# A change to a kernel

A Trainium2 kernel in raw Bass. Each change is traced through the code before it is run; then its result is given, and at the end why.

## The inputs

From the reference program:

~~~python
D_MODEL = 1024
BATCH = 1
SEQ = 1024
DEPTH = 2
CHUNK = 64
Q_BLOCK = 128
RMS_EPS = 1e-6
ROPE_BASE = 10000.0
RET_HEADS = 8
RET_QK_DIM = D_MODEL // RET_HEADS
RET_V_DIM = 2 * RET_QK_DIM
RET_QK_WIDTH = RET_HEADS * RET_QK_DIM
RET_WIDTH = RET_HEADS * RET_V_DIM
RET_IN = 2 * RET_QK_WIDTH + 2 * RET_WIDTH
MLA_HEADS = 8
MLA_NOPE = 128
MLA_ROPE = 64
MLA_V = 128
MLA_WIDTH = MLA_HEADS * MLA_V
Q_LORA = 384
KV_LORA = 256
MLA_IN = Q_LORA + MLA_WIDTH
DEPTH_2 = 1
N_MIXERS = 2
D_FF = 4 * D_MODEL
EPS = 1e-6
GLA_HEADS = 4
GLA_DK = D_MODEL // 2
GLA_DV = D_MODEL
GLA_HEAD_K = GLA_DK // GLA_HEADS
GLA_HEAD_V = GLA_DV // GLA_HEADS
GLA_GATE_RANK = 16
GLA_GATE_NORM = 16.0
GLA_CHUNK = 64
GLA_IN = 2 * GLA_DK + 2 * GLA_DV + GLA_GATE_RANK
FOX_HEADS = 16
FOX_HEAD_DIM = D_MODEL // FOX_HEADS
FOX_BLOCK = 128
FOX_IN = 3 * D_MODEL + FOX_HEADS + D_MODEL
_drawn_inputs = setup_inputs
def setup_inputs(seed=0):
    out = dict(first_inputs(seed))
    for name, value in second_inputs(seed + 1).items():
        if name != "x":
            out[name + "_2"] = value
    return out
def setup_inputs(seed=0):
    import zlib
    import numpy as np
    out = dict(_drawn_inputs(seed))
    spreads = {}
    factors = {'g_kv': 3.085,
     'g_kv_lat': 2.745,
     'g_pre_b': 2.803,
     'g_q_lat': 4.146,
     'g_post_b': 4.077,
     'l0_b_gk_2': 3.667,
     'l0_g_onorm_2': 9.0,
     'l0_norm_ffn_2': 3.868}
    for name, (base, spread) in spreads.items():
        noise = np.random.default_rng([zlib.crc32(name.encode()), seed]).standard_normal(out[name].shape)
        drawn = base * np.exp(spread * noise) if base else spread * noise
        out[name] = __import__('jax').numpy.asarray(drawn.astype(out[name].dtype))
    for name, factor in factors.items():
        out[name] = (out[name] * factor).astype(out[name].dtype)
    return out
~~~

## The kernel

This version passes the check below. Parts that the changes do not touch are left out, as marked.

~~~python
import math
import collections
import functools
import itertools
from contextlib import ExitStack
import concourse.bass as bass
import numpy as np
from concourse import mybir
F32 = mybir.dt.float32
F32R = mybir.dt.float32r
BF16 = mybir.dt.bfloat16
U32 = mybir.dt.uint32
# ... lines 13 to 16 left out
P = 128
SEQ = 1024
DM = 1024
NT = SEQ // P
KT = DM // P
HALF = 512
EPS = 1e-6
RET_HEADS = 8
RQK = DM // RET_HEADS
RV = 2 * RQK
RET_CHUNK = 64
RET_W = RET_HEADS * RV
# ... lines 29 to 34 left out
GV = 256
# ... lines 36 to 39 left out
def shape_constants():
# ... lines 41 to 54 left out
    log_g = np.log(1.0 - np.exp2(-5.0 - np.arange(RET_HEADS, dtype=np.float64)))
# ... lines 56 to 67 left out
    out["ret_carry"] = np.broadcast_to(np.exp(log_g * P)[None, :], (P, RET_HEADS)).astype(f).copy()
# ... lines 69 to 71 left out
def retention_chunks(w):
    w = w.reshape(DM, -1)
    q, k = (w[:, i * DM:(i + 1) * DM].reshape(DM, RET_HEADS, 2, RQK // 2) for i in range(2))
    v = w[:, 2 * DM:2 * DM + RET_W].reshape(DM, RET_HEADS, RV)
# ... lines 76 to 78 left out
    both = np.concatenate([heads[:, 0:3], gate[:, 0:1], heads[:, 3:6], gate[:, 1:2], heads[:, 6:8], gate[:, 2:4]], axis=1).reshape(DM, -1)
# ... lines 80 to 108 left out
def retention_and_latents(nc, block, held, held_heads, place, x, x_blocks, gain_in, w_chunks, gated, silu_a, heads_a, scale_a, w, gain, g_post, x_next, g_kv, g_pre,
# ... lines 110 to 114 left out
    KB = 1024
    GATES = RET_W // HALF
    CHUNKS = GATES + RET_HEADS
    HEAD_CHUNKS = (0, 1, 2, 4, 5, 6, 8, 9)
    GATE_CHUNKS = (3, 7, 10, 11)
    FINAL = CHUNKS - 1
# ... lines 121 to 124 left out
    with ExitStack() as ctx:
        def bank(name):
            return ctx.enter_context(nc.psum_tensor(name, [P, HALF], F32))
        sems, heads_sems = [], []
        def sem(name):
            sems.append(held.enter_context(nc.semaphore(name)))
            return sems[-1]
        def heads_sem(name):
            heads_sems.append(held_heads.enter_context(nc.semaphore("ra_" + name)))
# ... lines 134 to 160 left out
        Rl = place("ra_Rl", [P, RV], F32R, 190 * KB)
        decay = place("ra_decay", [P, 2, P], F32, 191 * KB)
        vh = place("ra_vh", [P, 2, RV], F32R, 192 * KB)
        vl = place("ra_vl", [P, 2, RV], F32R, 194 * KB)
        kzh = place("ra_kzh", [P, 2, RQK], F32R, 196 * KB)
# ... lines 166 to 172 stand in the diff
        Rh = place("ra_Rh", [P, RV], F32R, 203 * KB)
        oS = place("ra_oS", [P, 4, RV], F32, 204 * KB)
        SMALL = 212 * KB
        xi = place("ra_xi", [P, RET_HEADS], F32, SMALL)
        zeta = place("ra_zeta", [P, RET_HEADS], F32, SMALL + 32)
        carry = place("ra_carry", [P, RET_HEADS], F32, SMALL + 64)
# ... lines 179 to 184 left out
        xrms = place("ra_rx", [P, 2, NT], F32, SMALL + 288)
        zr = place("ra_zr", [P, RET_HEADS, NT], F32, SMALL + 352)
# ... lines 187 to 194 left out
        FIRST = [(c, p) for p in ORDERS[0] for c in range(2)] + [(c, p) for c in range(2, CHUNKS) for p in ORDERS[1]]
        PLACE = {key: n for n, key in enumerate(FIRST)}
        SNAPS = {key: 2 * n for n, key in enumerate(key for key in FIRST if key[1] in (0, 3, 4, 6))}
# ... lines 198 to 202 left out
        T_PLACE.update({(c, k): 4 * c + k for c in range(2, CHUNKS) for k in (T1, T2, T3, T4)})
# ... lines 204 to 227 left out
        LAST = RET_HEADS * NT
        OPENING, CLOSING = 2 * SLOTS + 8, CHUNKS * SLOTS - 4
        SCORES_AT = [OPENING + (CLOSING - OPENING) * s // (LAST - 1) for s in range(LAST)]
# ... lines 231 to 276 left out
        def pairs_of(stack, names):
            return [stack.enter_context(nc.psum_tensor("ra_" + n, [P, 2, HALF], F32)) for n in names]
        with ExitStack() as products:
            pair0, pair2, pair1, pair3 = pairs_of(products, ("even_ps", "apart_ps", "first_ps", "odd_ps"))
        with ExitStack() as core:
# ... lines 282 to 288 stand in the diff
        kv_ps1, cq_ps1 = bank("la_kv_ps1"), bank("la_cq_ps1")
        T_ps = [bank("la_T_ps0"), bank("la_T_ps1")]
        x_ps = ctx.enter_context(nc.psum_tensor("la_x_ps", [P, 2, HALF], F32))
        kv_ps = [bank("la_kv_ps0"), kv_ps1]
        cq_ps = [bank("la_cq_ps0"), cq_ps1]
# ... lines 294 to 321 left out
        decay_in = [heads_sem("decay_in0"), heads_sem("decay_in1")]
        scale_out, scale_in = ([heads_sem(f"scale_{way}{i}") for i in range(2)] for way in ("out", "in"))
        odd_out = [heads_sem(f"odd_out{i}") for i in range(4)]
        c_out = [heads_sem(f"c_out{i}") for i in range(4)]
        tile_in = [heads_sem(f"tile_in{i}") for i in range(4)]
        g_out = [heads_sem(f"g_out{t}") for t in range(NT)]
        (xu_done, xl_set, xg_done, xs_done, t_done, wh_done, wl_done, f_mm, snap_done, add_done, gm_done, post_done,
         turn_part, turn_done, odd_part, odd_turned, scaled_done, xss_done, xrms_part, xrms_done, zr_done,
         s_mm, attend_mm, vh_done, qh_done, kzl_done, vl_done, ql_done, sT_part, sTh_done, sT_done,
         R_part, Rh_done, R_done, o_copied, bn_part, mv_done, rstd_part, rstd_done, w0_upper, w0_lower, G_done) = (
            heads_sem(n) for n in (
                "xu_done xl_set xg_done xs_done t_done wh_done wl_done f_mm snap_done add_done gm_done post_done "
                "turn_part turn_done odd_part odd_turned scaled_done ss_done xrms_part xrms_done zr_done "
                "s_mm attend_mm vh_done qh_done kzl_done vl_done ql_done sT_part sTh_done sT_done "
# ... lines 336 to 344 stand in the diff
        TAIL = KW + LAG
        ROWS_AT = {(FINAL, 9): (0,), (FINAL, 10): (1,), (FINAL, 11): (2,), (FINAL, 12): (3,), (FINAL, 13): (4,), (CHUNKS, 0): (5,),
                   (CHUNKS, 1): (6,), (CHUNKS, 2): (7,), (CHUNKS, 4): (8, 9), (CHUNKS, 5): (10,), (CHUNKS, 7): (11,),
                   (CHUNKS, 8): (12,), (CHUNKS, 10): (13,), (CHUNKS, 11): (14,), (CHUNKS, 12): (15,)}
        def row_upper(act, kt):
            act.wait_ge(row_in[kt % 8], 16 * (kt // 8 + 1))
            act.activation(wh[kt][:, :], raw_rows[kt][:, :], ACT.Copy, scale=gain[:, kt:kt + 1]).then_inc(rows_h, 1)
        def row_lower(dve, kt):
            dve.wait_ge(rows_h, kt + 1)
            dve.scalar_tensor_tensor(wl[kt][:, :], raw_rows[kt][:, :], gain[:, kt:kt + 1], wh[kt][:, :].bitcast(F32),
                                     ALU.mult, ALU.subtract).then_inc(rows_l, 1)
        def gates_of(t, q):
# ... lines 357 to 364 stand in the diff
            if t < 2:
                dve.wait_ge(sg_first_in[t][q // 3], 16)
            else:
                dve.wait_ge(sg_in[q], 16 * (t - 1))
            dve.tensor_tensor(gates_of(t, q), g_bank(t, q)[:, :].rearrange("p (k n) -> p k n", k=4), gates_of(t, q),
                              ALU.mult).then_inc(prod_done, 1)
        def g_upper(act, t, q):
# ... lines 372 to 375 left out
            if t < 2 and q == 0:
                act.wait_ge(f_mm, 2 * PLACE[FINAL, 0] + 2)
            act.activation(gh[:, t % 2, 4 * q:4 * q + 4, :], gates_of(t, q), ACT.Copy).then_inc(gh_done, 1)
        def g_lower(pool, t, q):
            pool.wait_ge(gh_done, G_PLACE[t, q] + 1)
            if t < 2 and q == 0:
                pool.wait_ge(f_mm, 2 * PLACE[FINAL, 1] + 2)
            pool.tensor_tensor(gl[:, t % 2, 4 * q:4 * q + 4, :], gates_of(t, q), gh[:, t % 2, 4 * q:4 * q + 4, :].bitcast(F32),
                               ALU.subtract).then_inc(gl_done, 1)
        def turn(eng, h, half, n, buffer, part, done):
# ... lines 386 to 390 left out
            else:
                eng.wait_ge(snap_done, SNAPS[c, 6] + 2)
# ... lines 393 to 423 left out
        def _(sp):
# ... lines 425 to 448 left out
            def load_scale(half):
# ... lines 450 to 452 left out
                with nc.allow_non_contiguous_dma("one value of each token"):
                    sp.dma_start(scale_a[:, at].rearrange("a (t p) -> p (a t)", p=P), xrms[:, 1, tiles]).then_inc(scale_out[half], 16)
# ... lines 455 to 460 left out
            def load_decay(h):
                if h < 2:
                    sp.wait_ge(odd_turned, 2)
                else:
                    sp.wait_ge(sT_part, NT * (h - 1))
                sp.dma_start(decay[:, h % 2:h % 2 + 1, :], con["ret_decay"][:, h:h + 1, :]).then_inc(decay_in[h % 2], 16)
# ... lines 467 to 485 left out
            def load_tile(h, t):
# ... lines 487 to 493 left out
                if s >= 4:
                    sp.wait_ge(ql_done, s - 3)
                    sp.wait_ge(s_mm, s - 3)
                sp.dma_start(tile(t), heads_a[h, :, :, t * P:(t + 1) * P].rearrange("a p n -> p a n")).then_inc(tile_in[t % 4], 16)
            def store_output(h, t):
                sp.wait_ge(G_done, h * NT + t + 1)
                sp.dma_start(gated[t * P:(t + 1) * P, h * RV:(h + 1) * RV], oS[:, t % 4, :]).then_inc(g_out[t], 16)
            def load_row(kt):
                if kt < 8:
                    sp.wait_ge(f_mm, 2 * PLACE[FINAL, (3, 4, 2, 5)[kt // 2]] + 2)
                elif kt < 11 or kt == 15:
                    sp.wait_ge(f_mm, 2 * PLACE[FINAL, 5 if kt < 11 else 6] + 2)
                elif kt == 12:
                    wait_stored(sp, C22, FINAL)
                    wait_stored(sp, C12, FINAL)
                elif kt == 11:
# ... lines 510 to 515 left out
            def load_first_g(t):
                if t == 0:
                    sp.wait_ge(turn_done, 2 * (RET_HEADS - 1))
                else:
                    sp.wait_ge(wl_done, PLACE[FINAL, 2] + 1)
                sp.wait_ge(g_out[t], 16 * RET_HEADS)
# ... lines 522 to 524 left out
            def load_first_gates(t, rest):
                at = slice(3 * NQ, KW) if rest else slice(0, 3 * NQ)
                for place_of in (C11, C12):
                    wait_stored(sp, place_of, FINAL if rest else FINAL - 1)
                if not rest:
                    sp.wait_ge(wl_done, PLACE[FINAL, 6 if t else 5] + 1)
                    if t:
                        sp.wait_ge(t_done, T_PLACE[FINAL, T4])
                sp.dma_start(first_sg[t][:, at, :], gate_tiles(t)[:, at, :]).then_inc(sg_first_in[t][rest], 16)
            def core(c, slot):
# ... lines 535 to 538 left out
                if (at := tile_at(c, slot)) and at[1] == 1 and 1 <= at[0] < RET_HEADS - 1:
# ... lines 540 to 556 left out
            for dst, name in ((xi, "ret_xi"), (zeta, "ret_zeta"), (carry, "ret_carry")):
# ... lines 558 to 582 left out
            for c in range(2, CHUNKS):
                own = HEAD_CHUNKS.index(c) if c in HEAD_CHUNKS else None
                last = HEAD_CHUNKS.index(c - 1) if c - 1 in HEAD_CHUNKS else None
                for slot in range(SLOTS):
                    core(c, slot)
# ... lines 588 to 592 left out
                    elif c > 2:
# ... lines 594 to 597 left out
                    if c < FINAL and slot in (1, 4, 8, 10):
# ... lines 599 to 609 left out
                    if c == FINAL:
# ... lines 611 to 627 left out
            store_gates(FINAL, C12)
# ... lines 629 to 632 left out
            for slot in range(STORE):
                core(CHUNKS, slot)
            load_row(11)
            load_row(12)
            store_gates(FINAL, C21)
            sp.wait_ge(g_out[2], 16 * RET_HEADS)
            sp.dma_start(gin[:, :, :], gated[2 * P:3 * P, :].rearrange("p (k n) -> p k n", n=P)).then_inc(g_in[0], 16)
            for q in range(NQ):
                if q == 0:
                    wait_stored(sp, C11, FINAL)
                    wait_stored(sp, C21, FINAL)
# ... lines 644 to 648 left out
        def _(sp):
            def load_g(t):
                sp.wait_ge(gT_mm, G_PLACE[t - 1, NQ - 1] + 1)
                sp.wait_ge(g_out[t], 16 * RET_HEADS)
# ... lines 653 to 668 left out
            def load_x(t):
                sp.wait_ge(x_out[t % 2], 16 * (t // 2 + 1))
                if t < 2:
                    sp.wait_ge(ql_done, LAST)
                    sp.wait_ge(s_mm, LAST)
# ... lines 674 to 676 left out
            def load_piece(n):
# ... lines 678 to 681 left out
                elif n >= 3 * KT:
# ... lines 683 to 691 left out
            sp.wait_ge(attend_mm, LAST)
            sp.wait_ge(R_done, (NT - 1) * RET_HEADS)
# ... lines 694 to 730 left out
        def _(act):
# ... lines 732 to 754 left out
            def snap(c, p, j):
# ... lines 756 to 763 left out
                act.activation(formed_of(c)[place_of][:, j, :], chain(c)[:, j, :], ACT.Copy).then_inc(snap_done, 1)
# ... lines 765 to 771 left out
            def scores_step(h, t):
# ... lines 773 to 778 left out
                    act.wait_ge(wl_done, PLACE[1, 5] + 1)
                if s >= 2:
                    act.wait_ge(attend_mm, s - 1)
                act.wait_ge(tile_in[t % 4], 16 * (2 * h + t // 4 + 1))
                act.activation(qh[:, u, :], tile(t)[:, 0, :], ACT.Copy).then_inc(qh_done, 1)
                act.wait_ge(sT_part, s + 1)
# ... lines 785 to 796 stand in the diff
                        wait_stored(act, place_of, 1)
                if s >= 4:
                    act.wait_ge(g_out[(t + 4) % NT], 16 * (h if t < 4 else h + 1))
                act.activation(oS[:, t % 4, :], ok_ps[:, 0:RV], ACT.Copy, scale=xi[:, h:h + 1]).then_inc(o_copied, 1)
            def normalize(h, t):
                act.wait_ge(rstd_done, h * NT + t + 1)
                act.activation(oS[:, t % 4, :], oS[:, t % 4, :], ACT.Identity, scale=rstd[:, t, 1:2], bias=shift[:, t:t + 1]).then_inc(G_done, 1)
            def core(c, slot):
# ... lines 805 to 810 left out
                for at in PRODUCT_AT.get((c, slot), ()):
# ... lines 812 to 824 left out
            for n, (c, p) in enumerate(FIRST):
# ... lines 826 to 856 left out
                for j in range(2):
# ... lines 858 to 860 left out
                    core(c, slot)
# ... lines 862 to 871 left out
            for slot in range(TAIL):
                core(CHUNKS, slot)
                if slot == 0:
                    gates(FINAL, 2)
                if slot == 1:
                    gates(FINAL, 3)
# ... lines 878 to 957 left out
        def _(pool):
            def sum_of(c, k):
# ... lines 960 to 971 left out
                elif k == T3:
# ... lines 973 to 976 left out
                elif k == T2:
# ... lines 978 to 984 left out
            def rms_x(t):
                pool.wait_ge(xss_done, t + 1)
                i = ROWS[t]
                pool.tensor_scalar(xrms[:, 0, i:i + 1], xss[:, t:t + 1], 1.0 / DM, EPS, ALU.mult, ALU.add).then_inc(xrms_part, 1)
                pool.wait_ge(xrms_part, t + 1)
                pool.tensor_tensor(xrms[:, 1, i:i + 1], xrms[:, 0, i:i + 1], neghalf[:], ALU.pow).then_inc(xrms_done, 1)
            def scale_gates(c, order):
# ... lines 992 to 994 left out
                if place_of == C12:
                    pool.wait_ge(snap_done, SNAPS[c, 6] + 2)
# ... lines 997 to 1040 left out
            for c in range(2, CHUNKS + 1):
                head = HEAD_CHUNKS.index(c) if c in HEAD_CHUNKS else None
                for slot in range(SLOTS if c < CHUNKS else TAIL):
                    if slot == 0 and c - 1 in GATE_CHUNKS:
                        scale_gates(c - 1, 3)
                    if slot == 2 and c < CHUNKS:
# ... lines 1047 to 1049 left out
                    if c < CHUNKS:
                        if slot == 4 and head is None:
                            scale_gates(c, 0)
                        if slot == 6 and c < FINAL:
                            sum_of(c + 1, T1)
                        if slot == 9 and c < FINAL:
# ... lines 1056 to 1058 left out
                        if slot == 11 and c < FINAL:
# ... lines 1060 to 1062 left out
                    for at in PRODUCT_AT.get((c, slot), ()):
                        g_lower(pool, *at)
        @block.gpsimd
        def _(pool):
# ... lines 1067 to 1085 left out
            def rotate_key(t):
                H = MROPE // 2
# ... lines 1088 to 1116 left out
        def _(dve):
# ... lines 1118 to 1143 left out
            def add(c, kind, j):
                place_of, base, product_ = {1: (C11, 0, 1), 2: (C22, 4, 2), 5: (C21, 3, 5)}[kind]
                dst = formed_of(c)[place_of][:, j, :]
                dve.wait_ge(snap_done, SNAPS[c, base] + j + 1)
# ... lines 1148 to 1162 left out
                turn(dve, 1, half, 1 - half, turned_buffers[1], odd_part, odd_turned)
            def scores_step(h, t):
                s, u = h * NT + t, t % 2
                dve.wait_ge(s_mm, s + 1)
                if t == 0:
# ... lines 1168 to 1174 stand in the diff
                dve.wait_ge(vh_done, s + 1)
                if t < NT - 1:
                    dve.scalar_tensor_tensor(kzl[:, u, :], ts_ps[u][:, 0:P], zr[:, h, t:t + 1], kzh[:, u, :].bitcast(F32),
# ... lines 1178 to 1184 stand in the diff
                if t < NT - 1:
# ... lines 1186 to 1197 stand in the diff
                dve.wait_ge(bn_part, s + 1)
                if h:
                    dve.wait_ge(G_done, s - NT + 1)
                dve.bn_aggr(mv[:, t, :], bn[:, :]).then_inc(mv_done, 1)
            def core(c, slot):
# ... lines 1203 to 1206 left out
                for at in PRODUCT_AT.get((c, slot), ()):
# ... lines 1208 to 1217 left out
            for n, (c, p) in enumerate(FIRST):
# ... lines 1219 to 1244 left out
                if n == 11:
                    dve.wait_ge(xrms_done, NT)
                    dve.wait_ge(tables_in, 80)
                    dve.tensor_tensor(zr[:, :, :], xrms[:, 1:2, :].broadcast_to([P, RET_HEADS, NT]),
                                      zeta[:, :].rearrange("p (h n) -> p h n", n=1).broadcast_to([P, RET_HEADS, NT]),
# ... lines 1250 to 1257 left out
                for j in range(2):
                    if added(c, p):
                        add(c, added(c, p), j)
                    core(c, 2 * at + j)
            for slot in range(TAIL):
                core(CHUNKS, slot)
# ... lines 1264 to 1347 left out
        def _(pe):
            def x_ready(c, p, kt):
# ... lines 1350 to 1353 left out
                elif kt % 2 == 0:
                    pe.wait_ge(xl_set, {3: 12, 4: 14, 6: 16, 5: 18}[p] + kt // 2 + 1)
            def bank_ready(c, p, j):
                if p == 0 and c >= 2:
                    pe.wait_ge(snap_done, SNAPS[before(c), 6] + j + 1)
                elif p == 1 and c >= 2:
                    pe.wait_ge(add_done, ADDS[before(c), 5] + j + 1)
                elif p == 2:
                    pe.wait_ge(add_done, ADDS[c, 1] + j + 1)
                elif p in (3, 4, 6):
                    pe.wait_ge(snap_done, SNAPS[c, {3: 0, 4: 3, 6: 4}[p]] + j + 1)
                elif p == 5:
# ... lines 1366 to 1384 left out
            def scores_step(h, t):
                s, u = h * NT + t, t % 2
                if s == 0:
                    pe.wait_ge(ident_in, 16)
                    pe.wait_ge(add_done, ADDS[1, 5] + 2)
# ... lines 1390 to 1396 stand in the diff
            def three(out, high, low, start, stop):
                (ah, bh), (al, bl) = high, low
                pe.matmul(out, al, bh, start=start, stop=False)
                pe.matmul(out, ah, bl, start=False, stop=False)
                return pe.matmul(out, ah, bh, start=False, stop=stop)
            def attend_step(h, t):
                s, u = h * NT + t, t % 2
                if s == 0:
                    pe.wait_ge(snap_done, SNAPS[1, 6] + 2)
                pe.wait_ge(sT_done, s + 1)
                pe.wait_ge(vl_done, s + 1)
                pe.wait_ge(o_copied, s)
                if t == 0:
                    pe.wait_ge(R_part, (NT - 1) * h)
                o = ok_ps[:, 0:RV]
                last = three(o, (sTh[:, u, :], vh[:, u, :]), (sTl[:, u, :], vl[:, u, :]), True, t == 0)
                if t:
                    pe.wait_ge(ql_done, s + 1)
                    pe.wait_ge(R_done, states(h, t))
                    last = three(o, (qh[:, u, :], Rh[:, :]), (ql[:, u, :], Rl[:, :]), False, True)
                if t < NT - 1:
                    pe.wait_ge(kzl_done, states(h, t) + 1)
# ... lines 1419 to 1429 stand in the diff
                else:
                    pe.wait_ge(prod_done, {(1, 0): 1, (1, 2): 2, (0, 3): 3, (1, 3): 4}[t, q])
                pe.wait_ge(first_in[t], 16)
                for k in range(4):
                    last = pe.transpose(g_bank(t, q)[:, k * P:(k + 1) * P], first_gin[t][:, 4 * q + k, :], ident[:])
                last.then_inc(gT_mm, 1)
            def core(c, slot):
# ... lines 1437 to 1440 left out
                for at in EARLY.get((c, slot), ()):
                    transpose_first(*at)
            def close(t, kt):
# ... lines 1444 to 1446 left out
                if kt == 0:
                    if t == 0:
                        pe.wait_ge(snap_done, SNAPS[FINAL, 6] + 2)
                    else:
                        pe.wait_ge(add_done, ADDS[FINAL, 5] + 2)
# ... lines 1452 to 1460 left out
            for c, p in FIRST:
                for j in range(2):
                    project(c, p, j)
                    core(c, 2 * at_of(c, p) + j)
            for slot in range(TAIL):
# ... lines 1466 to 1469 left out
                core(CHUNKS, slot)
# ... lines 1471 to 1578 left out
Attended = collections.namedtuple("Attended", "last j_mm s_mm exp_done v_mm g_done g_out qrT_mm cleared twice_in vl_done")
def attention(place, sems, banks, kv, cq, spare, gains, w_head, silu_gate, con, ident, staging, gated, la, retired):
# ... lines 1581 to 1583 left out
    H = MLA_HEADS
    KB = 1024
# ... lines 1586 to 1612 left out
    vh, vl = (w[:, 4:8, :].rearrange("p (u a) (b n) -> p u (a b) n", u=2, n=P) for w in spare)
# ... lines 1614 to 1624 left out
    (mask_done, wh_done, wl_done, vh_done, vl_done, rh_done, rl_done, j_mm, jh_done, jl_done, s_mm, max_done,
     exp_done, inv_done, prob_done, T_mm, Th_done, Tl_done, v_mm, g_done) = (
        sem(n) for n in ("mask_done wh_done wl_done vh_done vl_done rh_done rl_done j_mm jh_done jl_done s_mm max_done "
# ... lines 1628 to 1641 left out
    FIRST = (0, 2, 1, 3)
# ... lines 1643 to 1708 left out
    def scalar(act, meanwhile):
# ... lines 1710 to 1717 left out
        def v_upper(h, slot):
            wait_alone(act)
            act.activation(vh[:, slot, :, :], v[:, :, ds(h * MV, MV)], ACT.Copy).then_inc(vh_done, 1)
# ... lines 1721 to 1819 left out
    def v_lower(eng, h, slot):
        eng.wait_ge(vh_done, h + 1)
        eng.tensor_tensor(vl[:, slot, :, :], v[:, :, ds(h * MV, MV)], vh[:, slot, :, :].bitcast(F32),
                          ALU.subtract).then_inc(vl_done, 1)
# ... lines 1824 to 1867 left out
    def vector(dve, meanwhile):
# ... lines 1869 to 1876 left out
        def maximum(h, i):
            dve.wait_ge(s_mm, NT * h + i + 1)
# ... lines 1879 to 1945 left out
    def tensor(pe, meanwhile):
# ... lines 1947 to 1966 left out
        def scores(h, i, u, older):
# ... lines 1968 to 1984 left out
            last.then_inc(s_mm, 1)
# ... lines 1986 to 1994 left out
        def values(h, j, slot):
            pe.wait_ge(Tl_done, last_group(h, 2 * j + 1) + 1)
            if j == 0:
                pe.wait_ge(vl_done, h + 1)
            else:
                pe.wait_ge(g_done, 4 * h + j)
            for k in range(2 * j + 2):
                a = P if k == 2 * j + 1 else 0
                last = three(v_ps[:, a:2 * P], ((vh[:, slot, k, :], vl[:, slot, k, :]), (pth[:, k, a:], ptl[:, k, a:])),
# ... lines 2004 to 2067 left out
    return (Attended(sg[:, (H - 1) % 2, :], j_mm, s_mm, exp_done, v_mm, g_done, g_out, qrT_mm, cleared, twice_in, vl_done),
# ... lines 2069 to 2087 left out
Heads = collections.namedtuple("Heads", "sr pieces wl_done z_mm exp_done g_out attend_mm qk_mm b_done mul_done vr_mm qk_copied "
                                        "silu_done mask_done R_done G_done score_mm")
Opening = collections.namedtuple("Opening", "meanwhile programs split wl_done y_mm y_done xl_done x_out attended")
Closing = collections.namedtuple("Closing", "meanwhile programs split wl_done y_mm y_done xa_done xv_done xs_done xn_done xT_mm x_out cleared")
def gla_heads(place, sems, banks, xT, gain, w_qk, w_vr, w_low, w_up, b_gk, masks, which, ident, neghalf, staging, arrived, gated, wb):
    KB = 1024
# ... lines 2094 to 2135 left out
    R = place("gl_R", [P, GV], F32, 196 * KB)
# ... lines 2137 to 2147 left out
    (ones_set, low_w_high, low_w_done, low_mm, low_high_done, low_done, up_high_done, up_done, wh_done, wl_done, z_mm, mn_done, d_done, e_done, ln_done, la_done, b_done, sub_done, exp_done,
     mul_done, qk_mm, qk_copied, vr_mm, silu_done, score_mm, part_done, mask_done, attend_mm, R_done,
     o_copied, sq_done, mo_done, ro_done, G_done) = (sem(n) for n in (
        "ones_set low_w_high low_w_done low_mm low_high_done low_done up_high_done up_done wh_done wl_done z_mm mn_done d_done e_done ln_done la_done b_done sub_done exp_done "
        "mul_done qk_mm qk_copied vr_mm silu_done score_mm part_done mask_done attend_mm R_done "
        "o_copied sq_done mo_done ro_done G_done").split())
    H = GLA_HEADS
    LAST = H * NT
# ... lines 2156 to 2259 left out
    def scalar(act, meanwhile):
# ... lines 2261 to 2285 left out
        def evacuate(s, h, t, older):
            act.wait_ge(vr_mm, s + 1)
            if older or t >= 4:
                act.wait_ge(attend_mm, s - 3)
# ... lines 2290 to 2293 left out
        def output(s, t, older):
            act.wait_ge(attend_mm, s + 1)
# ... lines 2296 to 2345 left out
        for s in range(LAST - 3, LAST):
            output(s, s % NT, 1)
            meanwhile(act, s - LAST + NT + 3)
# ... lines 2349 to 2391 left out
    def vector(dve, meanwhile):
# ... lines 2393 to 2399 left out
        def split_gates(h, only=None):
# ... lines 2401 to 2419 left out
        def exponents(h, c, older):
            dve.wait_ge(b_done, c + 1 if type(h) is int and h == 0 else h + 2)
            if older:
                dve.wait_ge(attend_mm, (h - 1) * NT + BT * c + BT)
# ... lines 2424 to 2464 left out
        def carry_state(s, t, older):
            dve.wait_ge(attend_mm, s + 1)
            if t == 0:
                dve.tensor_copy(R[:, :], k_ps[:, 0:GV]).then_inc(R_done, 1)
            else:
                dve.wait_ge(R_done, s)
                dve.scalar_tensor_tensor(R[:, :], R[:, :], last_decay[:, t:t + 1], k_ps[:, 0:GV],
                                         ALU.mult, ALU.add).then_inc(R_done, 1)
# ... lines 2473 to 2477 left out
        def gather_weights(s, older):
            dve.wait_ge(score_mm, s + 1)
            if older:
                dve.wait_ge(attend_mm, s)
# ... lines 2482 to 2552 left out
        for s in range(LAST, LAST + 4):
            if s < LAST + 3:
                carry_state(s - 3, s % NT + NT - 3, 1)
            gate(s - 4, s % NT + NT - 4)
            if s < LAST + 2:
                gather_weights(s - 2, 1)
            meanwhile(dve, s - LAST + NT)
    def tensor(pe, meanwhile):
# ... lines 2561 to 2577 left out
        def gates(h, only=None):
# ... lines 2579 to 2604 left out
        def attend(s, t, older):
            c, at = t // BT, slice(t % BT * P, (t % BT + 1) * P)
            pe.wait_ge(mask_done, s + 1)
            if older:
                pe.wait_ge(o_copied, s)
                pe.wait_ge(R_done, s)
            pe.matmul(o_ps[:, 0:GV], aT[:, :], v[:, t % 4, :], start=True, stop=(t == 0))
            if t:
                pe.matmul(o_ps[:, 0:GV], lv_rest[c][:, 0, at], R[:, :], start=False, stop=True)
            pe.matmul(k_ps[:, 0:GV], kt_[:, :], v[:, t % 4, :], start=True, stop=True).then_inc(attend_mm, 1)
# ... lines 2615 to 2662 left out
        for s in range(LAST, LAST + 3):
            meanwhile(pe, s - LAST + NT)
            attend(s - 3, s % NT + NT - 3, 1)
            if s < LAST + 2:
                scores(s - 2, H - 1, s % NT + NT - 2, 1)
    return (Heads(sr, PIECES * H, wl_done, z_mm, exp_done, g_out, attend_mm, qk_mm, b_done, mul_done, vr_mm, qk_copied,
                  silu_done, mask_done, R_done, G_done, score_mm),
            (sync, scalar, gpsimd, vector, tensor), (sync_early, scalar_early, gpsimd_early, vector_early))
def attention_closing(place, sems, banks, xT, w, x, g_post, ident, neghalf, staging, arrived, x_next, gated, at):
    KB = 1024
# ... lines 2673 to 2688 left out
    SMALL = 198 * KB + 512
# ... lines 2690 to 2708 left out
    def row_loaded(eng, kt):
        if kt < 2:
            eng.wait_ge(raw_in[kt], 16)
        elif kt < 6:
# ... lines 2713 to 2727 left out
    def sync_meanwhile(sp, opening):
        if opening:
# ... lines 2730 to 2736 left out
            sp.wait_ge(at.vl_done, MLA_HEADS)
# ... lines 2738 to 2757 left out
    def w_upper(act, kt):
# ... lines 2759 to 2761 left out
        if kt == 5:
            act.wait_ge(at.s_mm, NT * MLA_HEADS)
# ... lines 2764 to 2941 left out
    KB = 1024
# ... lines 2943 to 2948 left out
def gla_closing(place, sems, banks, xf, w, gain, x, g_ffn, ident, neghalf, staging, arrived, x_next, gated, gl, wb, retired):
    KB = 1024
# ... lines 2951 to 2967 left out
    SMALL = 198 * KB + 512 + 192
# ... lines 2969 to 2984 left out
    def load_g(sp, t):
        if t == 0:
            sp.wait_ge(gl.z_mm, GLA_HEADS + 1)
        elif t == 1:
# ... lines 2989 to 2994 left out
    def load_res(sp, t):
        if t < 2:
            sp.wait_ge(gl.attend_mm, GLA_HEADS * NT)
# ... lines 2998 to 3043 left out
    def g_upper(act, t, half):
        act.wait_ge(gT_mm, 2 * t + half + 1)
        if half == 0:
            if t < 2:
                act.wait_ge(gl.attend_mm, (GLA_HEADS - 1) * NT + NT // 2)
# ... lines 3049 to 3219 left out
    def transpose_x(pe, t, half):
# ... lines 3221 to 3223 left out
        if t == 0:
            pe.wait_ge(gl.R_done, GLA_HEADS * NT)
        elif t % 2:
# ... lines 3227 to 3229 left out
        elif half == 0:
# ... lines 3231 to 3236 left out
    def multiply(pe, t, kt):
        if kt == 0:
            if t == 0:
                pe.wait_ge(gl.silu_done, GLA_HEADS * NT)
            elif t == 1:
# ... lines 3242 to 3275 left out
def feed_forward(place, sems, banks, x, xf, w1, w2, g_final, neghalf, staging, hidden, out, gl, wc):
    KB = 1024
# ... lines 3278 to 3308 left out
    SMALL = 198 * KB
# ... lines 3310 to 3316 left out
    (final_in, out_done, t_done, wh_done, wl_done, f_mm, snap_done, add_done, c_done, formed_done, sh_done, sl_done, s4_done,
     th_done, ph_done, qh_done, pl_done, ql_done, p_mm, ev_done, late_h, late_l,
     y_mm, y_added, fin_done, ss_done, ms_done, rms_done) = (
        sem(n) for n in ("final_in out_done t_done wh_done wl_done f_mm snap_done add_done c_done formed_done sh_done sl_done "
                         "s4_done th_done ph_done qh_done pl_done ql_done p_mm ev_done late_h late_l "
# ... lines 3322 to 3324 left out
    FIRST = [(c, p) for p in range(2) for c in range(2)]
    FIRST = sorted(FIRST) + [(c, p) for c in range(2) for p in range(2, PRODUCTS)]
# ... lines 3327 to 3339 left out
    UNITS = [(g, p, c) for g, chunks in enumerate(GROUPS) for p in range(PRODUCTS) for c in chunks]
    LAST = len(UNITS)
# ... lines 3342 to 3360 left out
    def load_first(sp, c, blk):
        if c == 0:
            if blk in (B11, B21):
                sp.wait_ge(wc.wl_done, 7 + blk // 2)
            elif blk == B12:
# ... lines 3366 to 3369 left out
        elif c == 1:
            if blk == B11:
                sp.wait_ge(wc.y_done, NT)
            elif blk == B21:
# ... lines 3374 to 3389 left out
    def load_second(sp, c):
        if c >= 4:
            sp.wait_ge(ql_done, AT[6, c - 4] + 1)
        elif c == 0:
            sp.wait_ge(wl_done, PRODUCTS * END)
        elif c == 1:
# ... lines 3396 to 3470 left out
    def second_upper(act, n):
# ... lines 3472 to 3479 left out
        act.activation(slots[n % 3][2][:, :, :], second(c, p), ACT.Copy).then_inc(qh_done, 1)
# ... lines 3481 to 3493 left out
    def snap(act, c, p, j):
# ... lines 3495 to 3500 left out
        act.activation(formed[blk][:, j, :], chain(c)[:, j, :], ACT.Copy).then_inc(snap_done, 1)
# ... lines 3502 to 3507 left out
    def scalar(act):
# ... lines 3509 to 3534 left out
        for n in range(LAST):
            if n + 2 < len(UNITS):
                second_upper(act, n + 2)
            if n >= LAST - 4:
                late_upper(act, n - (LAST - 4))
# ... lines 3540 to 3576 left out
    def second_sum(pool, kind, c):
        w, one, two = w_raw[c % 4], v1[c % 2], v2[c % 2]
        if kind == "1":
            if c < 2:
                pool.wait_ge(wl_done, PRODUCTS * END + 5)
            else:
                pool.wait_ge(ql_done, AT[4, c - 2] + 1)
# ... lines 3584 to 3589 left out
        elif kind == "2":
            if c >= 2:
                pool.wait_ge(ql_done, AT[3, c - 2] + 1)
            pool.tensor_tensor(two[:, :, :], w[B22], one[:, :, :], ALU.subtract).then_inc(th_done, 1)
        else:
            pool.wait_ge(ql_done, AT[1, c] + 1)
# ... lines 3596 to 3632 left out
    def add_square(dve, c, p):
        form, of, at, snapped = {1: (A11, apart(c), 1, 0), 4: (A22, pair2, 2, 4), 5: (S3, pair2, 5, 2)}[p]
        dst = formed[form]
        for j in range(2):
            dve.wait_ge(snap_done, 8 * c + snapped + j + 1)
# ... lines 3638 to 3652 left out
    def last_hidden(dve, c):
        dve.wait_ge(snap_done, 8 * c + 8)
# ... lines 3655 to 3663 left out
    def second_lower(dve, n, side):
# ... lines 3665 to 3667 left out
        dve.wait_ge((ph_done, qh_done)[side], n + 1)
        dve.tensor_tensor(lower[:, :, :], src, upper[:, :, :].bitcast(F32), ALU.subtract).then_inc((pl_done, ql_done)[side], 1)
# ... lines 3670 to 3677 left out
        back, earlier = BEFORE[p]
# ... lines 3679 to 3684 left out
    def vector(dve):
# ... lines 3686 to 3722 left out
        for n in range(LAST):
# ... lines 3724 to 3731 left out
        evict(dve, LAST - 1, 1)
# ... lines 3733 to 3757 left out
    def tensor(pe):
        def inner(c, p):
# ... lines 3760 to 3774 left out
            for j in range(2):
                if p in (3, 4, 6):
                    pe.wait_ge(snap_done, 8 * c + {3: 0, 4: 2, 6: 4}[p] + j + 1)
                elif p == 5:
                    pe.wait_ge(add_done, 6 * c + 2 + j + 1)
                elif c > 1 and p == 0:
                    pe.wait_ge(snap_done, 8 * (c - 2) + 6 + j + 1)
                elif c == 0 and p == 2:
                    pe.wait_ge(add_done, j + 1)
                elif p == 2 or c > 1 and p == 1:
# ... lines 3785 to 3793 left out
        def outer(n):
# ... lines 3795 to 3797 left out
            pe.wait_ge(ql_done, n + 1)
            opens = c == GROUPS[g][0]
            for pair in range(2):
# ... lines 3801 to 3803 left out
                elif opens and g:
                    pe.wait_ge(ev_done, 14 * (g - 1) + (10, 12)[p] + pair + 1)
                elif opens and p != pair:
                    pe.wait_ge(add_done, 6 * END + (6 if p else 2))
                elif opens:
                    pe.wait_ge(snap_done, 8 * (NC if p else END))
# ... lines 3810 to 3817 left out
        def direct(t, apart):
            even = t % 2 == 0
            if t == 0:
                pe.wait_ge(pl_done, LAST + 1)
                pe.wait_ge(ql_done, LAST + 1)
# ... lines 3823 to 3829 left out
            a = [slots[(LAST + p) % 3][0:2] if even else late[0, (B21, B22)[p]] for p in range(2)]
            b = [[slots[LAST % 3][2:4], late[1, B12]], [slots[(LAST + 1) % 3][2:4], late[1, B22]]]
            i = t // 2
            for f, half in itertools.product(range(4), range(2)):
                if apart:
                    f, half = (f * 2 + half) % 4, (f * 2 + half) // 4
                if t == 0 and f == 2 and half == 0:
                    pe.wait_ge(pl_done, LAST + 2)
                    pe.wait_ge(ql_done, LAST + 2)
# ... lines 3839 to 3859 left out
def build(nc, t, out):
# ... lines 3861 to 3874 left out
    with ExitStack() as whole:
# ... lines 3876 to 3882 left out
        def place(name, shape, dt, offset):
            return nc.alloc_sbuf_tensor_at(name, shape, dt, offset=floor + offset)
        KB = 1024
# ... lines 3886 to 3889 left out
        with ExitStack() as opening:
            first = [opening.enter_context(nc.semaphore(n)) for n in (
# ... lines 3892 to 3903 left out
            with ExitStack() as fourth:
                def bank(name, shape=(P, HALF)):
                    return fourth.enter_context(nc.psum_tensor(name, list(shape), F32))
# ... lines 3907 to 3910 left out
            def attention_sems(name):
                attention_used.append(middle.enter_context(nc.semaphore(name, num=next(free))))
                return attention_used[-1]
            def sems(name):
                return whole.enter_context(nc.semaphore(name))
# ... lines 3916 to 3918 left out
        arrived = {stage: [whole.enter_context(nc.semaphore(f"{stage}_arrived{i}")) for i in range(2)]
                   for stage in ("close_b", "gla", "close_c")}
        xT = tuple(place(name, [P, KT, SEQ], F32R, at * KB) for name, at in (("x_upper", 0), ("x_lower", 32)))
        with ExitStack() as first:
            def bank(name, shape=(P, HALF)):
                return first.enter_context(nc.psum_tensor(name, list(shape), F32))
            heads_banks = (bank("gl_j_ps", (P, 2, HALF)), [bank("gl_vr_ps0"), bank("gl_vr_ps1")], bank("gl_l_ps"),
                           bank("gl_T_ps"), bank("gl_o_ps"), bank("gl_k_ps"))
        with ExitStack() as zeroth:
            def bank(name, shape=(P, HALF)):
                return zeroth.enter_context(nc.psum_tensor(name, list(shape), F32))
            y_ps = bank("wb_y_ps0", (P, 2, HALF)), (bank("wb_spare", (P, 2, HALF)), bank("wb_y_ps1", (P, 2, HALF)))[1]
            opening_banks = (y_ps, [bank("wb_x_ps0"), bank("wb_x_ps1")])
        with ExitStack() as second:
            def bank(name, shape=(P, HALF)):
                return second.enter_context(nc.psum_tensor(name, list(shape), F32))
# ... lines 3935 to 4023 left out
~~~

## The check

Each version is built for the chip and then run in the instruction-level simulator with its race detector on. The run must end, and the outputs must be finite and agree with the reference within bounds. A version can fail by a data race, a semaphore race, a deadlock, NaN or inf, wrong values, a read of memory that it has not written, or a refusal by the build. The simulator fills memory that was never written with NaN and refuses most reads of bytes that still belong to an earlier tile. The race detector takes semaphore waits and drains, with what follows from them, as order. Queue order serves between TensorE's matmuls and transposes, except in the row-tile case below; on another engine it does not order a compute instruction's write after an earlier compute instruction's read, whatever the distance. It also counts as data races, when nothing orders them, two engines on one PSUM bank and 32-partition quadrant, reads included; two matmuls from different row tiles of one tiling mode into one bank and quadrant; and two Pool instructions in which different Q7 cores both read or both write the same 16 partitions, the cores being counted from each operand's start partition. A wait on an engine's compute instruction covers its earlier compute instructions. Most reads of SBUF or PSUM bytes last written under another tensor's name are refused, padding included.

## Change 1, to the kernel above

~~~diff
--- before.py
+++ after.py
@@ -166,7 +166,6 @@
         kzl = place("ra_kzl", [P, 2, RQK], F32R, 197 * KB)
         qh = place("ra_qh", [P, 2, P], F32R, 198 * KB)
         ql = place("ra_ql", [P, 2, P], F32R, 199 * KB)
-        sT = place("ra_sT", [P, 2, P], F32, 200 * KB)
         sTl = place("ra_sTl", [P, 2, P], F32R, 200 * KB)
         sTh = place("ra_sTh", [P, 2, P], F32R, 201 * KB)
         R = place("ra_R", [P, RV], F32, 202 * KB)
@@ -282,7 +281,9 @@
             pairs_of(core, ("below0", "below1"))
             ts_ps = [core.enter_context(nc.psum_tensor(f"ra_T_ps{i}", [P, HALF], F32)) for i in range(2)]
             ok_ps = core.enter_context(nc.psum_tensor("ra_o_ps", [P, HALF], F32))
-            g_first = core.enter_context(nc.psum_tensor("ra_G_ps", [P, HALF], F32))
+            state_ps = core.enter_context(nc.psum_tensor("ra_R_ps", [P, HALF], F32))
+            state = state_ps[:, 0:RV]
+            sT = [ts_ps[u][:, 3 * P:4 * P] for u in range(2)]
         with ExitStack() as second:
             y_ps = [second.enter_context(nc.psum_tensor(f"wa_y_ps{i}", [P, 2, HALF], F32)) for i in range(2)]
             g_ps = [second.enter_context(nc.psum_tensor(f"wa_T_ps{i}", [P, HALF], F32)) for i in range(4)]
@@ -336,9 +337,9 @@
                 "R_part Rh_done R_done o_copied bn_part mv_done rstd_part rstd_done w0_upper w0_lower G_done").split())
         NEXT = w_next.shape[1]
         GROUPS = 16
-        EARLY = {(FINAL, 8): ((0, 0),), (FINAL, 13): ((0, 1),), (CHUNKS, 0): ((0, 2),), (CHUNKS, 1): ((1, 0),), (CHUNKS, 2): ((1, 1),),
+        EARLY = {(FINAL, 11): ((0, 0),), (FINAL, 13): ((0, 1),), (CHUNKS, 0): ((0, 2),), (CHUNKS, 1): ((1, 0),), (CHUNKS, 2): ((1, 1),),
                  (CHUNKS, 4): ((1, 2),), (CHUNKS, 5): ((0, 3),), (CHUNKS, 6): ((1, 3),)}
-        PRODUCT_AT = {(FINAL, 11): ((0, 0),), (FINAL, 13): ((0, 1),), (CHUNKS, 0): ((0, 2),), (CHUNKS, 1): ((1, 0),), (CHUNKS, 2): ((1, 1),),
+        PRODUCT_AT = {(FINAL, 12): ((0, 0),), (FINAL, 13): ((0, 1),), (CHUNKS, 0): ((0, 2),), (CHUNKS, 1): ((1, 0),), (CHUNKS, 2): ((1, 1),),
                       (CHUNKS, 4): ((1, 2),), (CHUNKS, 6): ((0, 3), (1, 3))}
         G_ORDER = [key for keys in EARLY.values() for key in keys] + [(t, q) for t in range(2, NT) for q in range(NQ)]
         G_PLACE = {key: n for n, key in enumerate(G_ORDER)}
@@ -357,8 +358,8 @@
             return (first_sg[t] if t < 2 else sg)[:, 4 * q:4 * q + 4, :]
         def g_bank(t, q):
             if t < 2:
-                return {(0, 0): g_first, (0, 1): ts_ps[0], (0, 2): ts_ps[1], (1, 0): g_first, (1, 1): ok_ps, (1, 2): ts_ps[0],
-                        (0, 3): ts_ps[1], (1, 3): g_first}[t, q]
+                return {(0, 0): ts_ps[0], (0, 1): ts_ps[1], (0, 2): state_ps, (1, 0): ts_ps[0], (1, 1): ok_ps, (1, 2): ts_ps[1],
+                        (0, 3): state_ps, (1, 3): ts_ps[0]}[t, q]
             return g_ps[q]
         def product(dve, t, q):
             dve.wait_ge(gT_mm, G_PLACE[t, q] + 1)
@@ -785,12 +786,14 @@
                 if t < NT - 1:
                     act.activation(kzh[:, u, :], ts_ps[u][:, 0:P], ACT.Copy, scale=zr[:, h, t:t + 1])
                 act.activation(vh[:, u, :], ts_ps[u][:, P:P + RV], ACT.Copy).then_inc(vh_done, 1)
-                act.activation(sTh[:, u, :], sT[:, u, :], ACT.Copy).then_inc(sTh_done, 1)
+                act.activation(sTh[:, u, :], sT[u], ACT.Copy).then_inc(sTh_done, 1)
             def attend_step(h, t):
                 s = h * NT + t
                 if t < NT - 1:
                     act.wait_ge(R_part, states(h, t) + 1)
-                    act.activation(Rh[:, :], R[:, :], ACT.Copy).then_inc(Rh_done, 1)
+                    act.activation(Rh[:, :], state, ACT.Copy).then_inc(Rh_done, 1)
+                if t < NT - 2:
+                    act.activation(R[:, :], state, ACT.Copy)
                 act.wait_ge(attend_mm, s + 1)
                 if s == 0:
                     for place_of in (C11, C21):
@@ -1168,7 +1171,7 @@
                     dve.wait_ge(decay_in[h % 2], 16 * (h // 2 + 1))
                 if s >= 2:
                     dve.wait_ge(attend_mm, s - 1)
-                dve.scalar_tensor_tensor(sT[:, u, :], ts_ps[u][:, 3 * P:4 * P], xrms[:, 1, t:t + 1], decay[:, h % 2, :],
+                dve.scalar_tensor_tensor(sT[u], sT[u], xrms[:, 1, t:t + 1], decay[:, h % 2, :],
                                          ALU.mult, ALU.mult).then_inc(sT_part, 1)
                 dve.wait_ge(qh_done, s + 1)
                 dve.tensor_tensor(ql[:, u, :], tile(t)[:, 0, :], qh[:, u, :].bitcast(F32), ALU.subtract).then_inc(ql_done, 1)
@@ -1178,7 +1181,7 @@
                                              ALU.mult, ALU.subtract).then_inc(kzl_done, 1)
                 dve.tensor_tensor(vl[:, u, :], ts_ps[u][:, P:P + RV], vh[:, u, :].bitcast(F32), ALU.subtract).then_inc(vl_done, 1)
                 dve.wait_ge(sTh_done, s + 1)
-                dve.tensor_tensor(sTl[:, u, :], sT[:, u, :], sTh[:, u, :].bitcast(F32), ALU.subtract).then_inc(sT_done, 1)
+                dve.tensor_tensor(sTl[:, u, :], sT[u], sTh[:, u, :].bitcast(F32), ALU.subtract).then_inc(sT_done, 1)
             def attend_step(h, t):
                 s = h * NT + t
                 dve.wait_ge(attend_mm, s + 1)
@@ -1186,12 +1189,12 @@
                     dve.wait_ge(Rh_done, states(h, t))
                     dve.wait_ge(R_done, states(h, t))
                     if t == 0:
-                        dve.tensor_copy(R[:, :], ok_ps[:, RV:2 * RV]).then_inc(R_part, 1)
+                        dve.tensor_copy(state, ok_ps[:, RV:2 * RV]).then_inc(R_part, 1)
                     else:
-                        dve.scalar_tensor_tensor(R[:, :], R[:, :], carry[:, h:h + 1], ok_ps[:, RV:2 * RV],
+                        dve.scalar_tensor_tensor(state, R[:, :], carry[:, h:h + 1], ok_ps[:, RV:2 * RV],
                                                  ALU.mult, ALU.add).then_inc(R_part, 1)
                     dve.wait_ge(Rh_done, states(h, t) + 1)
-                    dve.tensor_tensor(Rl[:, :], R[:, :], Rh[:, :].bitcast(F32), ALU.subtract).then_inc(R_done, 1)
+                    dve.tensor_tensor(Rl[:, :], state, Rh[:, :].bitcast(F32), ALU.subtract).then_inc(R_done, 1)
                 dve.wait_ge(o_copied, s + 1)
                 dve.wait_ge(mv_done, s)
                 dve.bn_stats(bn[:, :], oS[:, t % 4, :]).then_inc(bn_part, 1)
@@ -1390,7 +1393,7 @@
                 pe.wait_ge(tile_in[t % 4], 16 * (2 * h + t // 4 + 1))
                 if s >= 2:
                     pe.wait_ge(vl_done, s - 1)
-                    pe.wait_ge(sT_part, s - 1)
+                    pe.wait_ge(sT_done, s - 1)
                 for a in ((1, 2, 3) if t < NT - 1 else (2, 3)):
                     pe.transpose(ts_ps[u][:, (a - 1) * P:a * P], tile(t)[:, a, :], ident[:])
                 pe.matmul(ts_ps[u][:, 3 * P:4 * P], tile(t)[:, 1, :], tile(t)[:, 0, :], start=True, stop=True).then_inc(s_mm, 1)
@@ -1419,11 +1422,11 @@
                     last = three(ok_ps[:, RV:2 * RV], (kzh[:, u, :], vh[:, u, :]), (kzl[:, u, :], vl[:, u, :]), True, True)
                 last.then_inc(attend_mm, 1)
             def transpose_first(t, q):
-                if (t, q) == (0, 0):
-                    pe.wait_ge(snap_done, SNAPS[1, 6] + 2)
-                elif (t, q) in ((0, 1), (0, 2)):
-                    pe.wait_ge(vl_done, LAST + q - 2)
-                    pe.wait_ge(sT_part, LAST + q - 2)
+                if (t, q) in ((0, 0), (0, 1)):
+                    pe.wait_ge(vl_done, LAST + q - 1)
+                    pe.wait_ge(sT_done, LAST + q - 1)
+                elif (t, q) == (0, 2):
+                    pe.wait_ge(R_done, (NT - 1) * RET_HEADS)
                 elif (t, q) == (1, 1):
                     pe.wait_ge(o_copied, LAST)
                     pe.wait_ge(R_part, (NT - 1) * RET_HEADS)
~~~

### Trace

1. The hunks in order:
   - `sT` leaves SBUF (`ra_sT`, 200 KB); `sTl` keeps that offset.
   - `g_first` becomes `state_ps`, with `state` as columns 0:256. `sT[u]` becomes columns 384:512 of `ts_ps[u]`.
   - `EARLY` (0,0) moves to slot 11 and `PRODUCT_AT` (0,0) to slot 12.
   - `g_bank` remaps the eight first transposes over `ts_ps`, `state_ps` and `ok_ps`.
   - ScalarE reads `sT[u]` for `sTh`, and reads `state` for `Rh`. A new copy `R <- state` runs for t < 6.
   - VectorE scales `sT[u]` in place.
   - VectorE computes `sTl` from `sT[u]`.
   - VectorE writes `state` and computes `Rl` from it.
   - TensorE waits on `sT_done` where it waited on `sT_part`.
   - `transpose_first` gets new waits.

2. Bank release for `state_ps`. In `core`, `below0` and `below1` precede two `ts_ps` banks, then `ok_ps`, then this bank. It sits in the second half of the last projection pair. The first write to `state` follows `dve.wait_ge(attend_mm, s + 1)`. Attend step 0 on TensorE starts with `pe.wait_ge(snap_done, SNAPS[1, 6] + 2)`, so the removed wait in `transpose_first` has an equivalent upstream. `state` is written at t=0 by `tensor_copy` before any read.

3. Operand legality. The in-place scale takes one PSUM tensor (`sT[u]`), a pointer scalar and `decay` in SBUF. The state update takes `R` (SBUF) and `ok_ps`. `vl`, `kzl`, `sTl` and `Rl` each have one PSUM tensor input. All PSUM writes from VectorE are fp32. The Trainium skill's PSUM page allows one PSUM tensor input per VectorE instruction, so these are legal.

4. Scores step, s=0, u=0, on bank `ts_ps[0]`. TensorE fills columns 0:512 and increments `s_mm` to 1. VectorE waits for `s_mm` 1, scales columns 384:512 in place, and raises `sT_part` to 1. ScalarE passes `act.wait_ge(sT_part, s + 1)` and then reads the bank for `kzh` and `vh`, with `vh_done` becoming 1 on the latter. Up to there the bank passes from one engine to the next by a semaphore.

5. The next ScalarE instruction is `act.activation(sTh[:, u, :], sT[u], ACT.Copy).then_inc(sTh_done, 1)`, printed directly after the `vh` line with no wait between. It now reads `ts_ps[0]` columns 384:512. Meanwhile VectorE runs `dve.wait_ge(vh_done, s + 1)`, and at 1 starts `kzl`, whose input is `ts_ps[u][:, 0:P]`, followed by `vl` from columns 128:384. Does anything order `sTh` before `kzl`? `vh_done` is on the instruction before `sTh`, and a wait covers that instruction and earlier ones, not a later one. The wait that does cover it, `dve.wait_ge(sTh_done, s + 1)`, comes after both `kzl` and `vl`. In the other direction, ScalarE has no wait on `kzl_done` or `vl_done` before `sTh`. Both engines therefore read one bank over all 128 partitions, unordered.

6. Does it matter that both are reads of disjoint columns? The Trainium skill's PSUM page says any pairing of two engines on one bank and quadrant collides, ScalarE read with VectorE read included, and disjoint columns do not help. The check counts reads too. In the older code `sT` was in SBUF, so `sTh` touched no PSUM and the pair was harmless. The two start at about the same moment, both released by the completion of `vh`, so this is the normal schedule. At t=7 `kzl` is skipped, but `vl` takes its place against `sTh`. All 64 steps have the conflict.

7. The state bank, h=0, t=0. VectorE writes `state`, making `R_part` 1. ScalarE waits for 1, reads `state` into `Rh` (`Rh_done` 1), then reads `state` again into `R` without any increment. VectorE waits `Rh_done` 1 and reads `state` for `Rl`. Is the `R` copy ordered with `Rl`? `Rh_done` precedes the `R` copy, and ScalarE's next wait, `attend_mm` s+1, says nothing about `Rl`. This is a second unordered pair on one bank, for t=0 to 5.

8. `R` itself at t=1: VectorE reads `R` after the previous attend step's `dve.wait_ge(o_copied, s + 1)`. That increment is on a ScalarE instruction later than the `R` copy, so the value is complete. Overwriting `R` waits on `R_part` of the step whose VectorE instruction read it. At t=6 no copy is needed because the next head's t=0 starts from `ok_ps`.
   The same `o_copied` wait also puts the t=0 `R` copy before VectorE's next write of `state`. `Rl` is the only party left open.

9. TensorE reuse of `ts_ps[u]` at s=2: it waits for `vl_done` 1 and `sT_done` 1. `sT_done` follows `sTh_done`, so both engines' reads of step 0 are covered. No cycle arises, since step s needs only step s−2.

10. First transposes. (0,0) takes `ts_ps[0]` after `vl_done` 63 and `sT_done` 63, which is step 62 with u=0. (0,1) takes `ts_ps[1]` after 64. (0,2) takes `state_ps` after `R_done` 56, the last state at h=7, t=6, where no `R` copy is issued; the `Rh` read lies behind `Rh_done`. Reuse: (1,0) after product 1, (1,2) after product 2, (0,3) after 3, (1,3) after 4. These match `g_bank`'s previous users (0,0), (0,1), (0,2) and (1,0) in order. The slot count and the attend lag are left out, so slot timing is not fully traced, but no printed line closes a cycle.

11. Weighing: the scores-step pair (`sTh` against `kzl`) is met first, at h=0, t=0, on every schedule where ScalarE proceeds straight on from `vh`. The `R` copy against `Rl` follows in the first attend step. Both are PSUM bank conflicts that no printed wait orders. The forecast is a data race.

Verdict before the run: it fails with a data race (chance of passing: 4 in 100).

### Result

The version failed with a data race.

~~~text
PsumBankConflict: PSUM bank conflict (core 0): DVE READ(ra_T_ps0) and the earlier Activation READ(ra_T_ps0) both use PSUM bank 4, partitions 0-31, and nothing orders them: the earlier instruction is Activation instruction #81 and engine DVE is only synchronized with Activation instructions through #80.
Prior Instruction I-1390 : ACT Activation out=[dt.float32r@ra_sTh_117_set:[[256, 128], [1, 128]]] in=[dt.float32@ra_T_ps0_set+384:[[512, 128], [1, 128]], 0, 1, 0] func=ActivationFunctionType.Copy  update:S[ra_sTh_done]++1
Current Instruction I-4378 : DVE TensorScalarPtr wait:S[ra_vh_done]>=1 out=[dt.float32r@ra_kzl_113_set:[[256, 128], [1, 128]]] in=[dt.float32@ra_T_ps0_set:[[512, 128], [1, 128]], dt.float32@ra_zr_131_set:[[64, 128], [1, 1]], dt.float32@ra_kzh_112_set:[[256, 128], [1, 128]]] op0=AluOpType.mult reverse0=False op1=AluOpType.subtract reverse1=False apply_transpose=False is_tensor_scalar_addr=False is_scalar_tensor_tensor=True is_tensor_tensor_scan=False negate_second_output=False  update:S[ra_kzl_done]++1
~~~

## Trying a fix

Step 5 found this fault: Activation #81 is the `sTh` read of `ra_T_ps0` at column 384, while `ra_vh_done` at 1 synchronizes DVE's `kzl` only through #80. Step 7's `R` copy against `Rl` is the same slip. Each read must precede the increment already awaited.

~~~diff
--- before.py
+++ after.py
@@ -786,13 +786,13 @@
                 if t < NT - 1:
                     act.activation(kzh[:, u, :], ts_ps[u][:, 0:P], ACT.Copy, scale=zr[:, h, t:t + 1])
+                act.activation(sTh[:, u, :], sT[u], ACT.Copy).then_inc(sTh_done, 1)
                 act.activation(vh[:, u, :], ts_ps[u][:, P:P + RV], ACT.Copy).then_inc(vh_done, 1)
-                act.activation(sTh[:, u, :], sT[u], ACT.Copy).then_inc(sTh_done, 1)
             def attend_step(h, t):
                 s = h * NT + t
                 if t < NT - 1:
                     act.wait_ge(R_part, states(h, t) + 1)
+                    if t < NT - 2:
+                        act.activation(R[:, :], state, ACT.Copy)
                     act.activation(Rh[:, :], state, ACT.Copy).then_inc(Rh_done, 1)
-                if t < NT - 2:
-                    act.activation(R[:, :], state, ACT.Copy)
                 act.wait_ge(attend_mm, s + 1)
                 if s == 0:
~~~

`vh_done` now covers `kzh`, `sTh` and `vh`, so `kzl` and `vl` follow every ScalarE read of the bank. `Rh_done` likewise covers the `R` copy before `Rl`. No wait or count changes, and both moved instructions keep their buffer guards, so no cycle is added. The remaining risk is the remapped first transposes: the waits of the t=2 transposes on the same banks and the attend lag are left out, and a second fault could hide there. Chance of passing: 83 in 100.

The patched version passed the check.

The run confirms that the patched version passes, though not on a chip. The patch cures both pairs by order. It gives up freedom: `kzl` and `vl` now also wait for `sTh`, and `Rl` for the `R` copy. Moving `dve.wait_ge(sTh_done, s + 1)` ahead of both `kzl` and `vl` would mend the first pair too. Neither move was tested alone. The forecast left the t=2 waits open as left out; the check found no fault there.

## Why change 1 failed

A wait on an increment of an engine's compute instruction covers that instruction and the earlier compute ones, not the next. By the check's rule and the Trainium skill's PSUM page, two engines on one bank and quadrant need an order, reads and disjoint columns included. Before the change `sT` and `R` lay in SBUF, so `sTh` did not meet `kzl` in PSUM, and `Rl` read no PSUM; the `R` copy did not exist.

The PSUM page gives ScalarE-read with VectorE-read as raising `PSUM_COLLISION`, mostly with wrong data for the readers. On a chip the values read would be at risk whenever the two overlap, which their common release makes likely; this kernel was not run on one.

The trace in hindsight. Step 5 decided the case and holds, and step 11 rightly put that pair first, at h=0, t=0. Step 7's second pair, the `R` copy against `Rl`, was not reached by the failing run, and the patched version orders it as well, so no run shows it alone. Step 10 says that its slot timing rests on left-out lines; the pass settles for the simulator that those transposes, which the patch does not touch, raise no refusal.

To carry over. When a buffer moves from SBUF into a PSUM bank that other instructions already read, check every access to it against every other engine's access to that bank, reads included, and where a semaphore wait is to order them check that the count waited for is reached only by the last of the first engine's accesses, by a later compute instruction of that engine, by a drain of that engine or an instruction behind it, or by an instruction of any engine that comes after that engine's own wait for one of these.
